# A change to a kernel

A Trainium2 kernel in Tile for eight cores. Each change is traced through the code before it is run; then its result is given, and at the end why.

## The reference

~~~python
import jax, jax.numpy as jnp
from jax import lax
import numpy as np
D_MODEL = 2048
BATCH = 1
SEQ = 1024
DEPTH = 1
GRID_W = 64
NA_HEADS = 8
NA_HEAD_DIM = 128
NA_WIDTH = NA_HEADS * NA_HEAD_DIM
NA_MAX_ROWS = 8
NA_COLS = 16
SG_GROUPS = 8
SG_GROUP_DIM = 128
SG_WIDTH = SG_GROUPS * SG_GROUP_DIM
SG_CHUNK = 128
SPLIT_WIDTHS = (NA_WIDTH, NA_WIDTH, NA_WIDTH, NA_WIDTH, SG_WIDTH, SG_WIDTH, SG_WIDTH, D_MODEL, D_MODEL)
N_IN = sum(SPLIT_WIDTHS)
SPLIT_POINTS = tuple(int(s) for s in np.cumsum(SPLIT_WIDTHS)[:-1])
RMS_EPS = 1e-6
LN_EPS = 1e-5
kernel_name = "hybrid_natten_gmlp_encoder"
def rms_norm(x, g):
    xf = x.astype(jnp.float32)
    y = xf * lax.rsqrt(jnp.mean(xf * xf, axis=-1, keepdims=True) + RMS_EPS)
    return (y * g.astype(jnp.float32)).astype(x.dtype)
def layer_norm(x, g, b):
    xf = x.astype(jnp.float32)
    mu = jnp.mean(xf, axis=-1, keepdims=True)
    xc = xf - mu
    var = jnp.mean(xc * xc, axis=-1, keepdims=True)
    y = xc * lax.rsqrt(var + LN_EPS) * g.astype(jnp.float32) + b.astype(jnp.float32)
    return y.astype(x.dtype)
def neighbourhood_attention(q, k, v, rpb, rows):
    kr = min(NA_MAX_ROWS, rows)
    col = jnp.arange(GRID_W)
    col_start = jnp.clip(col - NA_COLS // 2, 0, GRID_W - NA_COLS)
    col_idx = col_start[:, None] + jnp.arange(NA_COLS)[None, :]
    dc = col_idx - col[:, None] + (NA_COLS - 1)
    rpb_c = rpb[:, :, dc]
    scale = NA_HEAD_DIM ** -0.5
    b = q.shape[0]
    def one_row(r):
        rs = jnp.clip(r - kr // 2, 0, rows - kr)
        k_rows = lax.dynamic_slice_in_dim(k, rs, kr, axis=1)
        v_rows = lax.dynamic_slice_in_dim(v, rs, kr, axis=1)
        k_win = k_rows[:, :, col_idx]
        v_win = v_rows[:, :, col_idx]
        q_r = lax.dynamic_index_in_dim(q, r, axis=1, keepdims=False)
        dr = rs + jnp.arange(kr) - r + (NA_MAX_ROWS - 1)
        bias = rpb_c[:, dr].transpose(0, 2, 1, 3)
        s = jnp.einsum('bqhd,bkqchd->bhqkc', q_r, k_win).astype(jnp.float32) * scale
        s = s + bias[None].astype(jnp.float32)
        p = jax.nn.softmax(s.reshape(b, NA_HEADS, GRID_W, kr * NA_COLS), axis=-1)
        p = p.reshape(s.shape).astype(v.dtype)
        return jnp.einsum('bhqkc,bkqchd->bqhd', p, v_win)
    out = lax.map(one_row, jnp.arange(rows))
    return out.transpose(1, 0, 2, 3, 4)
def spatial_gating(u, v, ln_g, ln_b, w_s, b_s):
    b, t, _ = v.shape
    v = layer_norm(v, ln_g, ln_b)
    vc = v.reshape(b, t // SG_CHUNK, SG_CHUNK, SG_GROUPS, SG_GROUP_DIM)
    s = jnp.einsum('gst,bntgc->bnsgc', w_s, vc) + b_s.T[None, None, :, :, None]
    return u * s.reshape(b, t, SG_WIDTH)
def hybrid_layer(x, pre_g, post_g, w_in, rpb, ln_g, ln_b, w_s, b_s, w_pa, w_pb, w_out):
    b, t, _ = x.shape
    rows = t // GRID_W
    h = rms_norm(x, pre_g)
    proj = jnp.einsum('btd,dn->btn', h, w_in)
    q, k, v, z_a, u, vs, z_b, g_a, g_b = jnp.split(proj, SPLIT_POINTS, axis=-1)
    grid = (b, rows, GRID_W, NA_HEADS, NA_HEAD_DIM)
    y_a = neighbourhood_attention(q.reshape(grid), k.reshape(grid), v.reshape(grid), rpb, rows)
    y_a = y_a.reshape(b, t, NA_WIDTH) * jax.nn.silu(z_a)
    y_b = spatial_gating(u, vs, ln_g, ln_b, w_s, b_s) * jax.nn.silu(z_b)
    merged = (jax.nn.sigmoid(g_a) * jnp.einsum('btc,cd->btd', y_a, w_pa)
              + jax.nn.sigmoid(g_b) * jnp.einsum('btc,cd->btd', y_b, w_pb))
    out = jnp.einsum('btd,de->bte', merged, w_out)
    return x + rms_norm(out, post_g)
def setup_float32(seed: int = 0) -> dict:
    key = jax.random.key(0)
    ks = jax.random.split(key, 14)
    f32 = jnp.float32
    n = lambda k, shape: jax.random.normal(k, shape, f32)
    return {
        "x": n(ks[0], (BATCH, SEQ, D_MODEL)),
        "pre_norm_g": 1.0 + 0.02 * n(ks[1], (DEPTH, D_MODEL)),
        "post_norm_g": 1.0 + 0.02 * n(ks[2], (DEPTH, D_MODEL)),
        "w_in": n(ks[3], (DEPTH, D_MODEL, N_IN)) * D_MODEL ** -0.5,
        "na_rpb": 0.1 * n(ks[4], (DEPTH, NA_HEADS, 2 * NA_MAX_ROWS - 1, 2 * NA_COLS - 1)),
        "sg_ln_g": 1.0 + 0.02 * n(ks[5], (DEPTH, SG_WIDTH)),
        "sg_ln_b": 0.02 * n(ks[6], (DEPTH, SG_WIDTH)),
        "sg_w": n(ks[7], (DEPTH, SG_GROUPS, SG_CHUNK, SG_CHUNK)) * SG_CHUNK ** -0.5,
        "sg_b": 1.0 + 0.02 * n(ks[8], (DEPTH, SG_GROUPS, SG_CHUNK)),
        "w_proj_a": n(ks[9], (DEPTH, NA_WIDTH, D_MODEL)) * NA_WIDTH ** -0.5,
        "w_proj_b": n(ks[10], (DEPTH, SG_WIDTH, D_MODEL)) * SG_WIDTH ** -0.5,
        "w_out": n(ks[11], (DEPTH, D_MODEL, D_MODEL)) * D_MODEL ** -0.5,
    }
def reference_float32(x, pre_norm_g, post_norm_g, w_in, na_rpb, sg_ln_g, sg_ln_b, sg_w, sg_b,
              w_proj_a, w_proj_b, w_out):
    for l in range(DEPTH):
        x = hybrid_layer(x, pre_norm_g[l], post_norm_g[l], w_in[l], na_rpb[l], sg_ln_g[l],
                         sg_ln_b[l], sg_w[l], sg_b[l], w_proj_a[l], w_proj_b[l], w_out[l])
    return x
_first_inputs = setup_float32
def setup_float32(seed=0):
    import zlib
    import numpy as np
    out = dict(_first_inputs(seed))
    spreads = {}
    factors = {'post_norm_g': 31.014,
     'na_rpb': 107.651,
     'sg_ln_g': 95.514,
     'sg_ln_b': 92.795,
     'sg_b': 109.005,
     'w_proj_a': 3.451}
    for name, (base, spread) in spreads.items():
        noise = np.random.default_rng([zlib.crc32(name.encode()), seed]).standard_normal(out[name].shape)
        drawn = base * np.exp(spread * noise) if base else spread * noise
        out[name] = __import__('jax').numpy.asarray(drawn.astype(out[name].dtype))
    for name, factor in factors.items():
        out[name] = (out[name] * factor).astype(out[name].dtype)
    return out
_narrow_inputs = setup_float32
def setup_float32(seed=0):
    out = dict(_narrow_inputs(seed))
    wider = {'post_norm_g': 3.11, 'sg_ln_g': 4.63, 'sg_ln_b': 4.63, 'sg_b': 4.63}
    for name, times in wider.items():
        mean = out[name].mean()
        out[name] = (mean + times * (out[name] - mean)).astype(out[name].dtype)
    return out
_drawn_inputs = setup_float32
def setup_float32(seed=0):
    import zlib
    import numpy as np
    out = dict(_drawn_inputs(seed))
    spreads = {}
    factors = {}
    for name, (base, spread) in spreads.items():
        noise = np.random.default_rng([zlib.crc32(name.encode()), seed]).standard_normal(out[name].shape)
        drawn = base * np.exp(spread * noise) if base else spread * noise
        out[name] = __import__('jax').numpy.asarray(drawn.astype(out[name].dtype))
    for name, factor in factors.items():
        out[name] = (out[name] * factor).astype(out[name].dtype)
    return out
def setup_inputs():
    return {k: jnp.asarray(v).astype(jnp.bfloat16) for k, v in setup_float32(0).items()}
def reference(**inputs):
    out = reference_float32(**{k: v.astype(jnp.float32) for k, v in inputs.items()})
    return jax.tree.map(lambda v: v.astype(jnp.bfloat16), out)
~~~

## The kernel

This version passes the check below.

~~~python
from concourse import bass, mybir
from concourse.libnrt import PhysicalAddress
from concourse.replica_groups import get_dma_mask_from_physical, logical_to_physical_core_id
F32 = mybir.dt.float32
BF = mybir.dt.bfloat16
ALU = mybir.AluOpType
ACT = mybir.ActivationFunctionType
AX = mybir.AxisListType
GROUPS = [list(range(8))]
NEG = -1.0e30
REST = {mybir.EngineType.PE, mybir.EngineType.DVE, mybir.EngineType.Activation, mybir.EngineType.Pool}
ALL8 = ("core_a", "core_b", "hbm")
def input_shard_spec():
    return {
        "x": (None, ALL8, None),
        "post_norm_g": (None, ALL8),
        "na_rpb": (None, ALL8, None, None),
        "sg_ln_g": (None, ALL8),
        "sg_ln_b": (None, ALL8),
        "sg_w": (None, ALL8, None, None),
        "sg_b": (None, ALL8, None),
        "w_proj_a": (None, None, ALL8),
        "w_proj_b": (None, None, ALL8),
        "w_out": (None, None, ALL8),
    }
def kernel(tc, ins, outs):
    nc = tc.nc
    V, S, P, T, D = nc.vector, nc.scalar, nc.gpsimd, nc.tensor, nc.sync
    out = outs[0][0]
    x = ins["x"][0]
    w_in = ins["w_in"][0]
    from contextlib import ExitStack
    with ExitStack() as es:
        es.enter_context(tc.manual_schedule(engines={mybir.EngineType.SP}))
        cst = es.enter_context(tc.sbuf_pool(name="cst", bufs=1))
        wts = es.enter_context(tc.sbuf_pool(name="wts", bufs=1))
        act = es.enter_context(tc.sbuf_pool(name="act", bufs=1))
        shr = es.enter_context(tc.sbuf_pool(name="shr", bufs=1))
        hT = [shr.tile([128, 4096], BF, name=f"hT{p}", tag=f"hm{p}") for p in range(4)]
        rsr = shr.tile([128, 8, 129], F32, name="rsr")
        sta = shr.tile([128, 8, 8, 6], F32, name="sta")
        ya = [shr.tile([128, 8, 512], BF, name=f"ya{h}") for h in range(2)]
        yb = [shr.tile([128, 8, 512], BF, name=f"yb{h}") for h in range(2)]
        PIECES = [(0, 1), (1, 1), (2, 2), (4, 2), (6, 2), (8, 4), (12, 4)]
        def hpiece(i):
            k0, n = PIECES[i]
            return hT[k0 // 4][:, 1024 * (k0 % 4):1024 * (k0 % 4 + n)].rearrange("p (r f) -> p r f", r=8)
        def hblk(k, t0, n):
            i = max(j for j in range(7) if PIECES[j][0] <= k)
            c = 128 * (k - PIECES[i][0])
            return hpiece(i)[:, t0:t0 + n, c:c + 128]
        mg0 = [shr.tile([128, 4096], BF, name=f"mg0{b}") for b in range(2)]
        ogc = [shr.tile([128, 8, 256], BF, name=f"og{n}", tag=f"og{n}") for n in range(3)]
        st_a = shr.tile([128, 3, 8, 1], F32, name="st_a")
        xs = shr.tile([128, 8, 256], BF, name="xs")
        shared1 = [t[:] for t in hT + mg0 + ogc] + [rsr[:], sta[:], st_a[:], xs[:]] + [t[:] for t in ya + yb]
        vrows = nc.dram_tensor("v_rows", [1024, 128], BF)
        vgrps = nc.dram_tensor("v_groups", [8, 16, 8, 128], BF)
        tabd = nc.dram_tensor("rpb_table", [128, 384], BF)
        scr = nc.dram_tensor("rpb_rows", [26, 497], BF)
        with tc.collective(replica_groups=GROUPS, shared_outs=shared1, sems=23) as cc:
            sem = list(cc.sems)
            def gather(dst, src, i, pat):
                inc = cc.remote_dma_broadcast_einops(dst, src, remote_sem=sem[i], repeat=pat)
                cc.wait_inc(sem[i], inc, acquire=[dst])
            with tc.psum_pool(name="ps0", bufs=1) as ps0, tc.manual_schedule(engines=REST):
                st = act.tile([16, 128], BF, name="st", tag="ptb", bufs=2)
                xo = act.tile([128, 2048], BF, name="xo")
                for a, b in ((0, 512), (512, 1024), (1024, 2048)):
                    D.dma_start(out=xo[:, a:b], in_=x[:, a:b])
                    if a == 0:
                        D.dma_start(out=st[:], in_=ins["pre_norm_g"][0].rearrange("(a b) -> a b", b=128))
                pida = S.partition_id()
                pid = D.partition_id()
                w1 = [wts.tile([128, 4, 4, 128], BF, name=f"w1_{p}", tag=f"w1_{p}") for p in range(4)]
                def load_w1(k0, n, eng, pid, parts, eng2=None, pid2=None):
                    rows = w_in[128 * k0:128 * (k0 + n), :]
                    w = w1[k0 // 4][:, k0 % 4:k0 % 4 + n]
                    for i in parts:
                        c = 128 * pid + (5120 if i == 3 else 1024 * i)
                        eng.dma_start(out=w[:, :, i, :], in_=rows[:, bass.ds(c, 128)].rearrange("(k p) n -> p k n", p=128))
                    if n <= 2:
                        for k in range(n):
                            if eng2 is not None and k == n - 1:
                                eng, pid = eng2, pid2
                            eng.dma_start(out=w[:, k, 0:3, :],
                                          in_=rows[128 * k:128 * k + 128, bass.ds(pid * 128, 3072)].rearrange(
                                              "p (s n) -> p s n", n=1024)[:, :, 0:128])
                ident = cst.tile([128, 128], BF, name="ident")
                P.memset(ident[:], 0.0)
                P.affine_select(out=ident[:], in_=ident[:], pattern=[[-1, 128]], compare_op=ALU.not_equal,
                                fill=1.0, base=0, channel_multiplier=1)
                pidp = P.partition_id()
                zero = act.tile([128, 512], BF, name="zero", tag="pr", bufs=2)
                V.memset(zero[:], 0.0)
                ones = cst.tile([128, 128], BF, name="ones")
                V.memset(ones[:], 1.0)
                eps = cst.tile([128, 1], F32, name="eps")
                V.memset(eps[:], 1e-6)
                j1 = cst.tile([128, 1], F32, name="j1")
                S.activation(j1[:], eps[:], ACT.Sqrt)
                load_w1(0, 1, S, pida, (3,))
                mhalf = cst.tile([128, 8], F32, name="mhalf")
                V.memset(mhalf[:], -0.5)
                gT = cst.tile([128, 17], F32, name="gT")
                wT = cst.tile([128, 128], BF, name="wT")
                Tc = cst.tile([128, 128], F32, name="Tc")
                warm = ps0.tile([128, 512], F32, name="warm")
                def spin(n):
                    for _ in range(n):
                        T.matmul(warm[:], lhsT=zero[:, 0:128], rhs=zero[:], start=True, stop=True)
                spin(4)
                stp = ps0.tile([128, 16], BF, name="stp")
                T.transpose(stp[:], st[:], ident[0:16, 0:16])
                V.tensor_copy(gT[:, 0:16], stp[:])
                sq = act.tile([128, 2048], BF, name="sq", tag="ot")
                ss = act.tile([128, 4], F32, name="ss")
                ms = act.tile([128, 2], F32, name="ms")
                rmsg = act.tile([128, 129], F32, name="rmsg", tag="os")
                dg = act.tile([128, 2, 128], BF, name="dg", tag="pn", bufs=2)
                for i, (k0, n) in enumerate(PIECES):
                    tp = ps0.tile([128, 4, 128], BF, name="tp", bufs=3)
                    for b in range(n):
                        T.transpose(tp[:, b, :], xo[:, 128 * (k0 + b):128 * (k0 + b) + 128], ident[:])
                    h_ = act.tile([128, n, 128], BF, name=f"hs{i}", tag=f"hs{i - 1}" if i else "hsa")
                    V.tensor_tensor(h_[:], tp[:, 0:n, :], gT[:, k0:k0 + n].unsqueeze(2).to_broadcast([128, n, 128]),
                                    ALU.mult)
                    gather(hpiece(i), h_[:].rearrange("p a b -> p (a b)"), i if i < 6 else 22,
                           "R p f -> S p R f")
                    if i >= 2:
                        spin((1, 1, 0, 0, 1)[i - 2])
                    if i == 0:
                        P.memset(w1[0][0:1, 1:2, :, 0:1], 0.0)
                        load_w1(1, 1, D, pid, (3,), S, pida)
                        for i in range(3):
                            S.activation(sq[:, 512 * i:512 * i + 512], xo[:, 512 * i:512 * i + 512], ACT.Square,
                                         accum_out=ss[:, i:i + 1])
                    elif 1 <= i <= 3:
                        load_w1(*PIECES[i + 1], P, pidp, (3,))
                    elif i == 4:
                        load_w1(*PIECES[5], P, pidp, (3, 2, 0, 1))
                    elif i == 5:
                        load_w1(*PIECES[6], P, pidp, (3, 2, 0, 1))
                V.tensor_tensor_reduce(out=sq[:, 1536:2048], in0=xo[:, 1536:2048], in1=xo[:, 1536:2048],
                                       scale=1.0, scalar=0.0, op0=ALU.mult, op1=ALU.add, accum_out=ss[:, 3:4])
                V.tensor_reduce(ms[:, 0:1], ss[:], AX.X, ALU.add)
                S.activation(ms[:, 1:2], ms[:, 0:1], ACT.Sqrt, scale=1.0 / 2048, bias=eps[:])
                V.reciprocal(rmsg[:, 128:129], ms[:, 1:2])
                V.tensor_scalar(dg[:, 0, :], ident[:], rmsg[:, 128:129], None, ALU.mult)
                V.scalar_tensor_tensor(dg[:, 1, :], ident[:], rmsg[:, 128:129], dg[:, 0, :], ALU.mult, ALU.subtract)
                wsg = cst.tile([128, 128], BF, name="wsg")
                P.dma_start(out=wsg[:], in_=ins["sg_w"][0, 0])
                bb = cst.tile([128, 128], BF, name="bb")
                P.dma_start(out=bb[:], in_=ins["sg_ln_b"][0].partition_broadcast(128))
                bsg = cst.tile([1, 128], BF, name="bsg")
                P.dma_start(out=bsg[:], in_=ins["sg_b"][0])
                rpb = ins["na_rpb"][0, 0].flatten()
                P.dma_start(out=scr[:, 0:465], in_=rpb.partition_broadcast(26))
                P.dma_start(out=scr[:, 465:497], in_=rpb[0:32].partition_broadcast(26))
                pg = cst.tile([128, 256], BF, name="pg")
                P.dma_start(out=pg[:], in_=ins["post_norm_g"][0].partition_broadcast(128))
                lg = cst.tile([128, 1], BF, name="lg")
                P.dma_start(out=lg[:], in_=ins["sg_ln_g"][0].rearrange("(p o) -> p o", o=1))
                Gr = cst.tile([128, 16, 24], BF, name="Gr")
                D.dma_start(out=tabd[:, :].rearrange("(r c) (a b) -> r (c a) b", c=8, b=24),
                            in_=bass.AP(scr[:, :].tensor, 497 + 7 * 31 + 7, [[466, 16], [31, 128], [1, 24]]))
                wz = [wts.tile([128, 4, 3, 128], BF, name=f"wz_{p}", tag=f"wz_{p}") for p in range(4)]
                def load_wz(i):
                    for p in range(4):
                        D.dma_start(out=wz[p][:, :, i, :],
                                    in_=w_in[512 * p:512 * p + 512, bass.ds(pid * 128 + 1024 * (3, 6, 4)[i], 128)].rearrange(
                                        "(k p) n -> p k n", p=128))
                load_wz(0)
                D.dma_start(out=Gr[:].rearrange("p a b -> p (a b)"), in_=tabd[:, :])
                load_wz(1)
                G = cst.tile([128, 3, 16, 8], BF, name="G")
                Gi = cst.tile([128, 3, 16, 8], BF, name="Gi")
                mrow = cst.tile([128, 16], BF, name="mrow")
                P.memset(mrow[:], 0.0)
                P.affine_select(out=mrow[:, 0:8], in_=mrow[:, 0:8], pattern=[[8, 8]], compare_op=ALU.is_ge,
                                fill=NEG, base=39, channel_multiplier=-1)
                P.affine_select(out=mrow[:, 8:16], in_=mrow[:, 8:16], pattern=[[-8, 8]], compare_op=ALU.is_ge,
                                fill=NEG, base=-40, channel_multiplier=1)
                mct = cst.tile([128, 16, 8], F32, name="mct")
                P.memset(mct[:], NEG)
                P.affine_select(out=mct[:], in_=mct[:], pattern=[[-8, 16], [-1, 8]], compare_op=ALU.is_ge,
                                fill=0.0, base=-1, channel_multiplier=1)
                P.affine_select(out=mct[:], in_=mct[:], pattern=[[8, 16], [0, 8]], compare_op=ALU.is_ge,
                                fill=0.0, base=7, channel_multiplier=-1)
                mcol = cst.tile([128, 2, 8], F32, name="mcol")
                V.tensor_reduce(mcol[:, 0, :], mct[:].rearrange("p r c -> p c r"), AX.X, ALU.add)
                V.tensor_scalar(mcol[:, 1, :], mcol[:, 0, :], -1.0, NEG, ALU.mult, ALU.add)
                V.tensor_tensor(G[:].rearrange("p k r c -> p r k c"), Gr[:].rearrange("p r (k c) -> p r k c", k=3),
                                mrow[:].unsqueeze(2).unsqueeze(3).to_broadcast([128, 16, 3, 8]), ALU.add)
                for i in range(2):
                    V.tensor_tensor(Gi[:, 2 * i], G[:, 2 * i], mcol[:, i, :].unsqueeze(1).to_broadcast([128, 16, 8]), ALU.add)
                V.tensor_copy(Gi[:, 1], G[:, 1])
                V.tensor_copy(gT[:, 16:17], lg[:])
            qT = act.tile([128, 1024], BF, name="qT")
            kT = act.tile([128, 1024], BF, name="kT")
            rsq = act.tile([128, 8, 128], F32, name="rsq", tag="z2a")
            vn0 = act.tile([128, 8, 128], BF, name="vn0")
            vv = act.tile([128, 8, 128], BF, name="vv")
            vsf = act.tile([128, 8, 128], F32, name="vsf", tag="vsf")
            stl = act.tile([128, 8, 6], F32, name="stl")
            with tc.psum_pool(name="ps1", bufs=1, reuse_waits="tile") as ps1:
                pv = [ps1.tile([128, 2, 256], F32, name=f"pv{i}") for i in range(4)]
                pk1 = ps1.tile([128, 512], F32, name="pk1")
                pq = [ps1.tile([128, 512], F32, name=f"pq{h}") for h in range(2)]
                pk = [ps1.tile([128, 512], F32, name="pk0"), pk1]
                with tc.manual_schedule(engines={mybir.EngineType.PE}):
                    def qk_piece(k0, n, groups):
                        for s, h in groups:
                            for k in range(k0, k0 + n):
                                T.matmul((pq, pk)[s][h][:].rearrange("p (a n) -> p a n", a=4),
                                         lhsT=w1[k // 4][:, k % 4, s, :],
                                         rhs=hblk(k, 4 * h, 4), start=(k == 0), stop=(k == 15))
                    def v_piece(k0, n):
                        for t in range(8):
                            for k in range(k0, k0 + n):
                                T.matmul(pv[t // 2][:, t % 2, :], lhsT=hblk(k, t, 1)[:, 0, :],
                                         rhs=w1[k // 4][:, k % 4, 2:4, :],
                                         start=(k == 0 and t % 2 == 0), stop=(k == 15),
                                         skip_group_check=True)
                    qk_piece(0, 1, [(0, 0), (0, 1), (1, 0)])
                    v_piece(0, 1)
                    for k0, n in ((1, 1), (2, 1), (3, 1)) + tuple(PIECES[3:]):
                        v_piece(k0, n)
                        if k0 == 2:
                            for i in range(2):
                                T.matmul(pk1[:, 0:128], lhsT=ones[:], rhs=dg[:, i, :], start=(i == 0), stop=(i == 1))
                            V.tensor_copy(rmsg[:, 0:128], pk1[:, 0:128])
                            gather(rsr[:], rmsg[:], 10, "R p f -> S p R f")
                            inc = cc.remote_dma_broadcast_einops(xs[:], xo[:].rearrange("p (s e) -> p s e", s=8), remote_sem=sem[21],
                                                                 rearrange="R p S e -> S p R e")
                            cc.wait_inc(sem[21], inc, acquire=[xs[:]])
                        qk_piece(k0, n, [(0, 0), (0, 1), (1, 0)])
                        if k0 >= 2:
                            qk_piece(0 if k0 == 2 else k0, 3 if k0 == 2 else n, [(1, 1)])
                V.tensor_scalar(rsq[:], rsr[:, :, 0:128], 128 ** -0.5, None, ALU.mult)
                for i in range(4):
                    for j in range(2):
                        t = 2 * i + j
                        S.mul(vn0[:, t, :], pv[i][:, j, 0:128], rsr[:, t, 128:129])
                        V.bn_stats(stl[:, t, :], pv[i][:, j, 128:256])
                    S.copy(vsf[:, 2 * i:2 * i + 2, :], pv[i][:, :, 128:256])
                D.dma_start(out=vrows[:, :].rearrange("(a p) d -> p a d", p=128), in_=vn0[:])
                D.dma_start(out=vgrps[:, :, :, :].rearrange("g r c d -> r g (c d)"),
                            in_=vrows[:, :].rearrange("(r g c) d -> r g (c d)", g=8, c=8))
                D.dma_start(out=vv[:], in_=vgrps[:, :, :, :].rearrange("g r c d -> (r c) g d"))
                gather(sta[:].rearrange("p a b c -> p a (b c)"), stl[:].rearrange("p b c -> p (b c)"), 11, "R p f -> S p R f")
                for h in range(2):
                    a = slice(4 * h, 4 * h + 4)
                    for s in range(2):
                        qo, ko = (t[:].rearrange("p (g a s c) -> p s a g c", g=8, a=8, s=2)[:, s, a] for t in (qT, kT))
                        qi, ki = (t[h][:].rearrange("p (a s g c) -> p s a g c", a=4, s=2, g=8)[:, s] for t in (pq, pk))
                        ri = rsr[:, a, 0:128].rearrange("p a (s g c) -> p s a g c", s=2, g=8)[:, s]
                        V.tensor_tensor(qo, qi, rsq[:, a].rearrange("p a (s g c) -> p s a g c", s=2, g=8)[:, s], ALU.mult)
                        V.tensor_tensor(ko, ki, ri, ALU.mult)
            load_wz(2)
            wpa = wts.tile([128, 8, 256], BF, name="wpa")
            D.dma_start(out=wpa[:], in_=ins["w_proj_a"][0].rearrange("(k p) n -> p k n", p=128))
            wpb = wts.tile([128, 8, 256], BF, name="wpb")
            D.dma_start(out=wpb[:], in_=ins["w_proj_b"][0].rearrange("(k p) n -> p k n", p=128))
            ps2 = es.enter_context(tc.psum_pool(name="ps2", bufs=1, reuse_waits="tile"))
            def acc_tile():
                return ps2.tile([128, 512], F32, name="acc", tag="acc", bufs=4)
            def proj_in(w, i, width, h):
                ps = acc_tile()
                for k in range(16):
                    p, b = k // 4, k % 4
                    lhsT = w[p][:, b, i, :] if width == 1 else w[p][:, b, 128 * i:128 * i + 128]
                    T.matmul(ps[:].rearrange("p (a n) -> p a n", a=4), lhsT=lhsT, rhs=hblk(k, 4 * h, 4),
                             start=(k == 0), stop=(k == 15))
                return ps
            z2a = act.tile([128, 1024], F32, name="z2a", tag="z2a")
            z2b = act.tile([128, 1024], F32, name="z2b")
            uz = act.tile([128, 1024], F32, name="uz")
            def rsv(h):
                return rsr[:, 4 * h:4 * h + 4, 0:128]
            def r4(ap):
                return ap.rearrange("p (a n) -> p a n", a=4)
            def silu2(dst, ps, h):
                c = slice(512 * h, 512 * h + 512)
                V.scalar_tensor_tensor(r4(dst[:, c]), r4(ps[:]), 0.5, rsv(h), ALU.mult, ALU.mult)
                th = act.tile([128, 512], F32, name="th", tag="th", bufs=2)
                S.activation(th[:], dst[:, c], ACT.Tanh)
                V.scalar_tensor_tensor(dst[:, c], th[:], 1.0, dst[:, c], ALU.add, ALU.mult)
            def attention(g):
                k0 = max(g - 1, 0)
                nb = 3 if 0 < g < 7 else 2
                tab = G[:, 1:3] if g == 0 else G[:, 0:2] if g == 7 else Gi[:]
                n = 128 * nb
                sp = ps2.tile([128, 384], F32, name="sp")
                T.matmul(sp[:, 0:n], lhsT=qT[:, 128 * g:128 * g + 128], rhs=kT[:, 128 * k0:128 * k0 + n],
                         start=True, stop=True)
                sb = act.tile([128, 384], F32, name="sb", tag="sb", bufs=2)
                mx = act.tile([128, 4], F32, name="mx", tag="mx", bufs=2)
                V.tensor_tensor_reduce(out=sb[:, 0:n], in0=sp[:, 0:n], in1=tab.rearrange("p k r c -> p (k r c)"),
                                       scale=1.0, scalar=-3.0e38, op0=ALU.add, op1=ALU.max,
                                       accum_out=mx[:, 0:1])
                V.tensor_scalar(mx[:, 1:2], mx[:, 0:1], -1.0, None, ALU.mult)
                pr = act.tile([128, 384], BF, name="pr", tag="pr", bufs=2)
                S.activation(pr[:, 0:n], sb[:, 0:n], ACT.Exp, bias=mx[:, 1:2], accum_out=mx[:, 2:3])
                V.reciprocal(mx[:, 3:4], mx[:, 2:3])
                pn = act.tile([128, 384], BF, name="pn", tag="pn", bufs=2)
                V.tensor_scalar(pn[:, 0:n], pr[:, 0:n], mx[:, 3:4], None, ALU.mult)
                pt = ps2.tile([128, 384], BF, name="pt")
                for b in range(nb):
                    T.transpose(pt[:, 128 * b:128 * b + 128], pn[:, 128 * b:128 * b + 128], ident[:])
                ptb = act.tile([128, 384], BF, name="ptb", tag="ptb", bufs=2)
                S.copy(ptb[:, 0:n], pt[:, 0:n])
                return k0, nb, ptb
            zas = [proj_in(wz, 0, 1, h) for h in range(2)]
            for h in range(2):
                silu2(z2a, zas[h], h)
            wtp = ps2.tile([128, 128], BF, name="wtp", tag="pt")
            T.transpose(wtp[:], wsg[:], ident[:])
            V.tensor_copy(wT[:], wtp[:])
            tps = ps2.tile([128, 128], F32, name="tps", tag="op", bufs=2)
            T.matmul(tps[:], lhsT=bb[:], rhs=wT[:], start=True, stop=False)
            T.matmul(tps[:], lhsT=ones[0:1, :], rhs=bsg[:], start=False, stop=True)
            V.tensor_copy(Tc[:], tps[:])
            yos = [act.tile([128, 512], BF, name=f"yao{h}", tag=f"hs{1 + h}") for h in range(2)]
            for i in range(2):
                op = ps2.tile([128, 512], F32, name="op", bufs=2)
                for jj in range(4):
                    k0, nb, ptb = attention(4 * i + jj)
                    for b in range(nb):
                        T.matmul(op[:, 128 * jj:128 * jj + 128], lhsT=vv[:, k0 + b, :],
                                 rhs=ptb[:, 128 * b:128 * b + 128], start=(b == 0), stop=(b == nb - 1))
                for h in range(2):
                    zv, yv = (t.rearrange("p (r g c) -> p r g c", r=8, g=8)[:, :, 4 * i:4 * i + 4]
                              for t in (z2a[:, 512 * h:512 * h + 512], yos[h][:]))
                    V.tensor_tensor(yv, op[:].rearrange("p (g r c) -> p r g c", g=4, r=16)[:, 8 * h:8 * h + 8], zv, ALU.mult)
            for h in range(2):
                gather(ya[h][:], yos[h][:], 6 + h, "R p f -> S p R f")
            mv = act.tile([128, 8, 2], F32, name="mv")
            for t in range(8):
                tmp = act.tile([128, 8, 6], F32, name="tmp", tag="tmp", bufs=2)
                V.tensor_copy(tmp[:], sta[:, :, t, :])
                V.bn_aggr(mv[:, t, :], tmp[:].rearrange("p a b -> p (a b)"))
            ve = act.tile([128, 8], F32, name="ve")
            rcol = rsr[:, :, 128]
            V.tensor_tensor(ve[:], mv[:, :, 1], rcol, ALU.mult)
            V.tensor_tensor(ve[:], ve[:], rcol, ALU.mult)
            V.tensor_scalar(ve[:], ve[:], 1e-5, None, ALU.add)
            rl = act.tile([128, 8], F32, name="rl")
            P.tensor_tensor(rl[:], ve[:], mhalf[:], ALU.pow)
            V.tensor_tensor(rl[:], rl[:], rcol, ALU.mult)
            vn = act.tile([128, 8, 128], BF, name="vn")
            for t in range(8):
                V.tensor_scalar(vn[:, t, :], vsf[:, t, :], mv[:, t, 0:1], rl[:, t:t + 1], ALU.subtract, ALU.mult)
            zbs = [proj_in(wz, 1, 1, h) for h in range(2)]
            for h in range(2):
                silu2(z2b, zbs[h], h)
                P.tensor_tensor(r4(z2b[:, 512 * h:512 * h + 512]), r4(z2b[:, 512 * h:512 * h + 512]), rsv(h), ALU.mult)
            us = [proj_in(wz, 2, 1, h) for h in range(2)]
            for h in range(2):
                c = slice(512 * h, 512 * h + 512)
                V.tensor_tensor(uz[:, c], us[h][:], z2b[:, c], ALU.mult)
            for h in range(2):
                c = slice(512 * h, 512 * h + 512)
                gps = ps2.tile([128, 4, 128], F32, name="op", tag="op", bufs=2)
                for t in range(4):
                    T.matmul(gps[:, t, :], lhsT=vn[:, 4 * h + t, :], rhs=wT[:], start=True, stop=True)
                sgv = act.tile([128, 4, 128], F32, name="sgv", tag="th", bufs=2)
                V.scalar_tensor_tensor(sgv[:], gps[:], gT[:, 16:17],
                                       Tc[:].unsqueeze(1).to_broadcast([128, 4, 128]), ALU.mult, ALU.add)
                yo = act.tile([128, 512], BF, name=f"ybo{h}", tag=f"hs{3 + h}")
                V.tensor_tensor(yo[:], sgv[:].rearrange("p a b -> p (a b)"), uz[:, c], ALU.mult)
                gather(yb[h][:], yo[:], 8 + h, "R p f -> S p R f")
            wg = []
            for p in range(4):
                w = wts.tile([128, 4, 512], BF, name=f"wg_{p}", tag=f"w1_{p}")
                rows = w_in[512 * p:512 * p + 512, :]
                for i in range(2):
                    D.dma_start(
                        out=w[:, :, 256 * i:256 * i + 256],
                        in_=rows[:, bass.ds(pid * 256 + 7168 + 2048 * i, 256)].rearrange("(k p) n -> p k n", p=128),
                    )
                wg.append(w)
            wo = []
            for p in range(4):
                w = wts.tile([128, 4, 256], BF, name=f"wo_{p}", tag=f"wz_{p}")
                D.dma_start(out=w[:], in_=ins["w_out"][0][512 * p:512 * p + 512, :].rearrange("(k p) n -> p k n", p=128))
                wo.append(w)
            sg4 = [act.tile([128, 4, 512], BF, name=f"sig{h}", tag=("z2a", "vsf")[h]) for h in range(2)]
            def gate(h, i):
                ps = proj_in(wg, i, 2, h)
                th = act.tile([128, 512], F32, name="th", tag="th", bufs=2)
                V.tensor_tensor(r4(th[:]), r4(ps[:]), rsv(h), ALU.mult)
                S.activation(th[:], th[:], ACT.Tanh, scale=0.5)
                V.tensor_scalar(sg4[h][:, i, :], th[:], 1.0, 0.5, ALU.add, ALU.mult)
            def merge(h, b, send):
                pa = acc_tile()
                for r in range(8):
                    T.matmul(pa[:], lhsT=wpa[:, r, 128 * b:128 * b + 128], rhs=ya[h][:, r, :],
                             start=(r == 0), stop=(r == 7))
                m1 = act.tile([128, 512], F32, name="m1", tag="th", bufs=2)
                V.tensor_tensor(m1[:], pa[:], sg4[h][:, b, :], ALU.mult)
                m2 = act.tile([128, 512], F32, name="m2", tag="sb", bufs=2)
                mo = act.tile([128, 512], BF, name=f"mo{h}{b}", tag=f"hs{1 + 2 * h + b}")
                w = 512 // len(send)
                for i, (dst, sm_) in enumerate(send):
                    c = slice(w * i, w * i + w)
                    pb = acc_tile()
                    for r in range(8):
                        T.matmul(pb[:, 0:w], lhsT=wpb[:, r, 128 * b:128 * b + 128], rhs=yb[h][:, r, c],
                                 start=(r == 0), stop=(r == 7))
                    V.tensor_tensor(m2[:, c], pb[:, 0:w], sg4[h][:, 2 + b, c], ALU.mult)
                    V.tensor_tensor(mo[:, c], m1[:, c], m2[:, c], ALU.add)
                    gather(dst, mo[:, c], sm_, "R p f -> S p R f")
            def r8(ap):
                return ap.rearrange("p (r f) -> p r f", r=8)
            def project(n, mgs):
                po = ps2.tile([128, 256], F32, name="acc", tag="acc", bufs=4)
                for b in range(2):
                    for r in range(8):
                        kb = 2 * r + b
                        T.matmul(po[:], lhsT=mgs[b](r), rhs=wo[kb // 4][:, kb % 4, :],
                                 start=(b == 0 and r == 0), stop=(b == 1 and r == 7))
                return po
            ogf, fin, lsem = {}, [], []
            def ev_a(n, po, st, sm_):
                s1 = act.tile([128, 1], F32, name="s1", tag="s1", bufs=4)
                junk = act.tile([128, 256], BF, name="junk", tag="pr", bufs=2)
                S.activation(junk[:], po[:], ACT.Square, accum_out=s1[:])
                gather(st, s1[:], sm_, "R p f -> S p R f")
                ogf[n] = act.tile([128, 256], F32, name="ogf", tag="ogf", bufs=3)
                V.tensor_tensor(ogf[n][:], po[:], pg[:], ALU.mult)
            def to_first(dst, src, sm_, last):
                for arm in tc.SwitchCoreId([mybir.EngineType.Pool, mybir.EngineType.SP], n=128):
                    r = arm.logical % 8
                    chip = arm.logical - r
                    first = PhysicalAddress.from_phys(logical_to_physical_core_id(chip))
                    cc.remote_dma(dst[:, r, :], src, remote_sem=sem[sm_], pid=first.pnc, routing_id=first.rid,
                                  dma_engine_mask=get_dma_mask_from_physical(arm.pa.phys, first.phys),
                                  local_sem=lsem[0])
                    if last:
                        n = bin(get_dma_mask_from_physical(arm.pa.phys, first.phys)).count("1")
                        cc.wait_inc(lsem[0], n * last, acquire_for_writing=[f[:] for f in fin[-last:]],
                                    block_collective=True)
                    if r == 0:
                        total = sum(bin(get_dma_mask_from_physical(logical_to_physical_core_id(chip + q),
                                                                   first.phys)).count("1") for q in range(8))
                        cc.wait_inc(sem[sm_], total, acquire=[dst])
                        yield
            def ev_b(n, st, on_pool):
                sm = act.tile([128, 3], F32, name="sm", tag="sm", bufs=4)
                V.tensor_reduce(sm[:, 0:1], st[:, :, 0], AX.X, ALU.add)
                if on_pool:
                    V.tensor_scalar(sm[:, 1:2], sm[:, 0:1], 1.0 / 2048, 1e-6, ALU.mult, ALU.add)
                    P.tensor_tensor(sm[:, 2:3], sm[:, 1:2], mhalf[:, 0:1], ALU.pow)
                else:
                    S.activation(sm[:, 1:2], sm[:, 0:1], ACT.Sqrt, scale=1.0 / 2048, bias=eps[:])
                    V.reciprocal(sm[:, 2:3], sm[:, 1:2])
                f = act.tile([128, 256], BF, name="fin", tag="fin", bufs=8)
                fin.append(f)
                V.scalar_tensor_tensor(f[:], ogf[n][:], sm[:, 2:3], xs[:, n, :], ALU.mult, ALU.add)
            def ev_c(n, dst, sm_, last=0):
                for _ in to_first(dst, fin[n][:], sm_, last):
                    D.dma_start(out=out[128 * n:128 * n + 128, :], in_=dst.rearrange("p r e -> p (r e)"))
            def mg0s(n):
                return [lambda r, b=b: r8(mg0[b][:])[:, r, 128 * n:128 * n + 128] for b in range(2)]
            lsem.append(sem[20])
            sta_ap = [st_a[:, n] for n in range(3)]
            with tc.manual_schedule(engines=REST):
                for i in range(4):
                    gate(0, i)
                for b in range(2):
                    merge(0, b, [(r8(mg0[b][:]), 12 + b)])
                gate(1, 0)
                gate(1, 1)
                for n in range(3):
                    po = project(n, mg0s(n))
                    if n:
                        ev_b(n - 1, sta_ap[n - 1], True)
                    ev_a(n, po, sta_ap[n], 14 + n)
                    if n:
                        ev_c(n - 1, ogc[n - 1][:], 17 + n - 1)
                gate(1, 2)
                ev_b(2, sta_ap[2], True)
                ev_c(2, ogc[2][:], 19, 3)
                gate(1, 3)
                junk0 = act.tile([128, 1], F32, name="junk0")
                S.activation(junk0[:], sg4[1][:, 3, 0:1], ACT.Sqrt)
        mg1 = [shr.tile([128, 4096], BF, name=f"mg1{b}", tag=f"hm{b}") for b in range(2)]
        og34 = shr.tile([128, 2, 8, 256], BF, name="og34", tag="hm2")
        og5 = shr.tile([128, 8, 256], BF, name="og5", tag="hm3")
        og67 = [shr.tile([128, 8, 256], BF, name=f"og{n}", tag=f"og{n - 6}") for n in (6, 7)]
        st_b = shr.tile([128, 5, 8, 1], F32, name="st_b")
        with tc.collective(replica_groups=GROUPS, shared_outs=[t[:] for t in mg1 + og67] + [og34[:], og5[:], st_b[:]],
                           sems=14) as cc:
            sem = list(cc.sems)
            lsem[0] = sem[13]
            mg11 = [mg1[1][:, 0:2048], mg1[1][:, 2048:4096]]
            def mg1s(n):
                i = n - 4
                return [lambda r: r8(mg1[0][:])[:, r, 128 * i:128 * i + 128],
                        lambda r: r8(mg11[i // 2])[:, r, 128 * (i % 2):128 * (i % 2) + 128]]
            stb_ap = {n: st_b[:, n - 3] for n in range(3, 8)}
            dsts = {3: og34[:, 0], 4: og34[:, 1], 5: og5[:], 6: og67[0][:], 7: og67[1][:]}
            with tc.manual_schedule(engines=REST):
                merge(1, 0, [(r8(mg1[0][:]), 0)])
                merge(1, 1, [(r8(mg11[0]), 1), (r8(mg11[1]), 2)])
                for n in range(3, 8):
                    po = project(n, mg0s(3) if n == 3 else mg1s(n))
                    if n > 3:
                        ev_b(n - 1, stb_ap[n - 1], False)
                    ev_a(n, po, stb_ap[n], n)
                    if n > 3:
                        ev_c(n - 1, dsts[n - 1], n + 4)
                ev_b(7, stb_ap[7], False)
                ev_c(7, dsts[7], 12, 5)
~~~

## The check

Each version is built for the chip and then run in the instruction-level simulator with its race detector on. The run must end, and the outputs must be finite and agree with the reference within bounds. A version can fail by a data race, a semaphore race, a deadlock, NaN or inf, wrong values, a read of memory that it has not written, or a refusal by the build. The simulator fills memory that was never written with NaN and refuses most reads of bytes that still belong to an earlier tile. Tile gives a tile its slot at its first write; tiles of one tag take their slots in the order in which the code first writes them, while other ready work may be reordered; a deadlock over slots is found when the kernel is built.

## Change 1, to the kernel above

~~~diff
--- before.py
+++ after.py
@@ -41,12 +41,12 @@
         sta = shr.tile([128, 8, 8, 6], F32, name="sta")
         ya = [shr.tile([128, 8, 512], BF, name=f"ya{h}") for h in range(2)]
         yb = [shr.tile([128, 8, 512], BF, name=f"yb{h}") for h in range(2)]
-        PIECES = [(0, 1), (1, 1), (2, 2), (4, 2), (6, 2), (8, 4), (12, 4)]
+        PIECES = [(0, 1), (1, 1), (2, 1), (3, 1), (4, 2), (6, 2), (8, 4), (12, 4)]
         def hpiece(i):
             k0, n = PIECES[i]
             return hT[k0 // 4][:, 1024 * (k0 % 4):1024 * (k0 % 4 + n)].rearrange("p (r f) -> p r f", r=8)
         def hblk(k, t0, n):
-            i = max(j for j in range(7) if PIECES[j][0] <= k)
+            i = max(j for j in range(8) if PIECES[j][0] <= k)
             c = 128 * (k - PIECES[i][0])
             return hpiece(i)[:, t0:t0 + n, c:c + 128]
         mg0 = [shr.tile([128, 4096], BF, name=f"mg0{b}") for b in range(2)]
@@ -58,7 +58,7 @@
         vgrps = nc.dram_tensor("v_groups", [8, 16, 8, 128], BF)
         tabd = nc.dram_tensor("rpb_table", [128, 384], BF)
         scr = nc.dram_tensor("rpb_rows", [26, 497], BF)
-        with tc.collective(replica_groups=GROUPS, shared_outs=shared1, sems=23) as cc:
+        with tc.collective(replica_groups=GROUPS, shared_outs=shared1, sems=24) as cc:
             sem = list(cc.sems)
             def gather(dst, src, i, pat):
                 inc = cc.remote_dma_broadcast_einops(dst, src, remote_sem=sem[i], repeat=pat)
@@ -73,13 +73,13 @@
                 pida = S.partition_id()
                 pid = D.partition_id()
                 w1 = [wts.tile([128, 4, 4, 128], BF, name=f"w1_{p}", tag=f"w1_{p}") for p in range(4)]
-                def load_w1(k0, n, eng, pid, parts, eng2=None, pid2=None):
+                def load_w1(k0, n, eng, pid, parts, rest=True, eng2=None, pid2=None):
                     rows = w_in[128 * k0:128 * (k0 + n), :]
                     w = w1[k0 // 4][:, k0 % 4:k0 % 4 + n]
                     for i in parts:
                         c = 128 * pid + (5120 if i == 3 else 1024 * i)
                         eng.dma_start(out=w[:, :, i, :], in_=rows[:, bass.ds(c, 128)].rearrange("(k p) n -> p k n", p=128))
-                    if n <= 2:
+                    if n <= 2 and rest:
                         for k in range(n):
                             if eng2 is not None and k == n - 1:
                                 eng, pid = eng2, pid2
@@ -125,22 +125,25 @@
                     h_ = act.tile([128, n, 128], BF, name=f"hs{i}", tag=f"hs{i - 1}" if i else "hsa")
                     V.tensor_tensor(h_[:], tp[:, 0:n, :], gT[:, k0:k0 + n].unsqueeze(2).to_broadcast([128, n, 128]),
                                     ALU.mult)
-                    gather(hpiece(i), h_[:].rearrange("p a b -> p (a b)"), i if i < 6 else 22,
+                    gather(hpiece(i), h_[:].rearrange("p a b -> p (a b)"), i if i < 6 else 16 + i,
                            "R p f -> S p R f")
                     if i >= 2:
-                        spin((1, 1, 0, 0, 1)[i - 2])
+                        spin((1, 0, 1, 0, 0, 1)[i - 2])
                     if i == 0:
                         P.memset(w1[0][0:1, 1:2, :, 0:1], 0.0)
-                        load_w1(1, 1, D, pid, (3,), S, pida)
+                        load_w1(1, 1, D, pid, (3,), True, S, pida)
                         for i in range(3):
                             S.activation(sq[:, 512 * i:512 * i + 512], xo[:, 512 * i:512 * i + 512], ACT.Square,
                                          accum_out=ss[:, i:i + 1])
-                    elif 1 <= i <= 3:
+                    elif i == 1:
+                        load_w1(2, 1, P, pidp, (3,))
+                        load_w1(3, 1, P, pidp, (3,), False)
+                    elif i == 2:
+                        load_w1(3, 1, P, pidp, ())
+                    elif i == 3 or i == 4:
                         load_w1(*PIECES[i + 1], P, pidp, (3,))
-                    elif i == 4:
-                        load_w1(*PIECES[5], P, pidp, (3, 2, 0, 1))
-                    elif i == 5:
-                        load_w1(*PIECES[6], P, pidp, (3, 2, 0, 1))
+                    elif i == 5 or i == 6:
+                        load_w1(*PIECES[i + 1], P, pidp, (3, 2, 0, 1))
                 V.tensor_tensor_reduce(out=sq[:, 1536:2048], in0=xo[:, 1536:2048], in1=xo[:, 1536:2048],
                                        scale=1.0, scalar=0.0, op0=ALU.mult, op1=ALU.add, accum_out=ss[:, 3:4])
                 V.tensor_reduce(ms[:, 0:1], ss[:], AX.X, ALU.add)
~~~

### Trace

1. The diff in order.
 - `PIECES` becomes eight entries: (2,2) is split into (2,1) and (3,1). This touches the regions of `hT[0]` behind `hpiece` and every user of `PIECES`.
 - `hblk` searches `range(8)`.
 - The first collective takes `sems=24`.
 - `load_w1` gains a positional `rest=True` before `eng2`, and its short-piece branch needs `n <= 2 and rest`.
 - The piece loop signals on `i if i < 6 else 16 + i`. The spin tuple has six entries. The load calls are redistributed over i = 1..6.
 - Through `enumerate(PIECES)`, tag `hs6` appears and the `h_` sizes under `hs1`..`hs6` change.
 - No hunk touches the PE section in `ps1`, which contains `tuple(PIECES[3:])`.

2. Pieces and addresses. `hpiece(2)` is `hT[0][:, 2048:3072]` and `hpiece(3)` is `hT[0][:, 3072:4096]`, each viewed as r=8, f=128. `hpiece(4)` has k0=4, n=2, so it is `hT[1][:, 0:2048]`; `hpiece(5)` is `hT[1][:, 2048:4096]`; pieces 6 and 7 are all of `hT[2]` and `hT[3]`. `hblk(3, t0, n)` takes j=3, so c=0. `hblk(7, ...)` takes j=5, so c=128. `hblk(15, ...)` takes j=7, so c=384. Each block is read where its gather wrote it.

3. Semaphores. Do two streams share one? Pieces 0..5 use 0..5, piece 6 uses 16+6=22 and piece 7 uses 23. The others in this collective are 6..9 (ya, yb), 10 (rsr), 11 (sta), 12 and 13 (mg0), 14..16 (st_a), 17..19 (ogc), 20 (local) and 21 (xs). All of 0..23 are used once, and `sems=24` covers index 23. No sharing.

4. The weight loads, by hand.
 - k=0: `load_w1(0, 1, S, pida, (3,))` loads slot 3 and, with `rest` true, slots 0:3.
 - i=0: `load_w1(1, 1, D, pid, (3,), True, S, pida)` puts True in `rest`, so `eng2=S` and `pid2=pida` as before.
 - i=1: (2,1) loads slot 3 and slots 0:3 of k=2. (3,1) with False loads only slot 3 of k=3.
 - i=2: `load_w1(3, 1, P, pidp, ())` has an empty parts loop, and the rest branch loads slots 0:3 of k=3.
 - i=3: PIECES[4]=(4,2). i=4: PIECES[5]=(6,2). i=5: PIECES[6]=(8,4) with four parts. i=6: PIECES[7]=(12,4) with four parts.
 
 Every k from 0 to 15 has all four slots written, each once. The queue engine and register match: P with `pidp`. The added DMAs are plain copies from Pool, which is legal.

5. Spin and PSUM in `ps0`. i runs 2..7, so index i-2 runs 0..5 in a six-entry tuple. `tp` stays [128,4,128] BF, 1024 bytes in one bank, with three buffers. `tp[:, 0:n, :]` with n=1 meets `gT[:, k0:k0+1]` broadcast to [128,1,128]. Shapes agree.

6. Tags. `h_` uses hsa, hs0, hs1, ..., hs6. Later users are `yao0`, `yao1` on hs1, hs2; `ybo0`, `ybo1` on hs3, hs4; `mo` on hs1..hs4. These are first written after the corresponding `h_` tile in code order, and `h_` tiles are released once the transpose-piece send is done. hs5 and hs6 have one tenant each. No slot cycle arises.

7. Space: hs6 adds 1024 bytes per partition. In bytes:
 - cst: 5582.
 - wts: 16384 + 12288 + 8192 = 36864.
 - shr: hT 32768, rsr 4128, sta 1536, ya and yb 32768, mg0 16384, ogc 12288, xs 4096, st_a and st_b 256, total 104224.
 - act: about 63292, with the hs tags at 256 + 256 + 6·1024 = 6656, `fin` 4096, `th` 4096, `sb` 4096 and `ogf` 3072 among them.
 
 The sum is 209962. The Trainium skill's SBUF page gives about 208 KiB usable, 212992 bytes. About 3000 bytes remain; padding some twenty small tiles to 32 bytes costs roughly 500. It fits.

8. The PE loop, which the diff leaves as is: `for k0, n in ((1, 1), (2, 1), (3, 1)) + tuple(PIECES[3:]):`. Which pieces does the slice now give? Before, `PIECES[3]` was (4,2), so the trips were 1, 2, 3, 4-5, 6-7, 8-11, 12-15. Now `PIECES[3]` is (3,1). The trips are (1,1), (2,1), (3,1), (3,1), (4,2), (6,2), (8,4), (12,4). The pair (3,1) occurs twice.

9. What does the repeat do? `v_piece(3, 1)` issues, for t = 0..7, a matmul into `pv[t // 2][:, t % 2, :]` with `start=(k == 0 and t % 2 == 0)`, false at k=3. `qk_piece(3, 1, [(0, 0), (0, 1), (1, 0)])` and, since k0 >= 2, `qk_piece(3, 1, [(1, 1)])` use `start=(k == 0)`, false too. The PSUM page of the Trainium skill states that a matmul without `first_mm` adds where the written bit is set. The bits were set by the earlier trips: k=0 for q, k0 and v, and the `qk_piece(0, 3, [(1, 1)])` of trip k0=2 for `pk1`. So the second trip adds the k=3 product again.

10. Could anything hide or cancel it? Evacuation reads `pq`, `pk` and `pv` directly, scaling by `rsr`, which comes from the squares of `x` and is not doubled. The `k0 == 2` block with `rsr` and `xs` still runs once, so no gather is duplicated. Operands on the second trip are already landed and unchanged, so there is no race, unwritten read or hang. The group's stop comes at k=15 as before.

11. Size of the error. q, k, v and vs become the true projection plus one extra block of 128 of 2048 terms. With independent terms the extra part has relative size sqrt(128/2048) = 0.25. The gating layer norm rescales vs but does not remove a perturbation in another direction. Attention values carry the 25 percent straight into `y_a`, and q, k shift scores as well. The final rms norm preserves direction errors, and `post_norm_g` is scaled by 31, so the normalized branch dominates the residual x. The difference is far beyond bf16 rounding.

12. Remaining uses of `PIECES`: `load_w1(*PIECES[i + 1], ...)` was walked in step 4; `proj_in` uses `hblk` with k = 0..15 once each, so z, u and gates are right.

13. Weighing. Addresses, semaphores, loads, tags and space all close. The only fault is block k=3 accumulated twice into q, k, v and vs, certain on every schedule and finite. The forecast is a run that ends with finite outputs outside the bounds.

Verdict before the run: it gives wrong values (chance of passing: 2 in 100).

### Result

The version gave wrong values.

~~~text
AssertionError: relative error 1.475767e-01 > 2e-2
assert 0.1475767454748382 < 0.02
~~~

## Trying a fix

Steps 8 and 9 found it: `tuple(PIECES[3:])` now begins with (3, 1), which the literal `((1, 1), (2, 1), (3, 1))` already holds, so block k=3 is added twice to `pq`, `pk` and `pv`. That gives the relative error 1.475767e-01 against 2e-2. The slice has to start at (4, 2), which is `PIECES[4]`.

~~~diff
--- before.py
+++ after.py
@@ -228,5 +228,5 @@
                     qk_piece(0, 1, [(0, 0), (0, 1), (1, 0)])
                     v_piece(0, 1)
-                    for k0, n in ((1, 1), (2, 1), (3, 1)) + tuple(PIECES[3:]):
+                    for k0, n in ((1, 1), (2, 1), (3, 1)) + tuple(PIECES[4:]):
                         v_piece(k0, n)
                         if k0 == 2:
~~~

The trips become 1, 2, 3, 4-5, 6-7, 8-11 and 12-15, so each k enters every accumulator once, and the stop still comes at k=15. The patch adds no tile, semaphore or DMA. The remaining risk is a fault that the wrong values hid; the failing run already built and ended with its eight pieces, 24 semaphores and split weight loads, which leaves little room for one. Chance of passing: 95 in 100.

The patched version passed the check.

The pass confirms that the repeated trip for k=3 was the whole fault, and that no second one lay behind it for this check; the patched version was not run on a chip. Starting the tail at `PIECES[4:]` cures the accumulation itself. It gives up no part of the change: the eight pieces, 24 semaphores and split weight loads stay. The printed code shows no other slice of `PIECES` to mend.

## Why change 1 failed

The deciding rule is on the PSUM page of the Trainium skill: a matmul without `first_mm` adds where the written bit is set. By that rule a chip would also compute the doubled block (not run). In the first kernel the same line was right because `PIECES[3]` was `(4, 2)` there, just past the three blocks that the literal names.

The trace in hindsight. The forecast was right. Step 8 decided it, by expanding the slice into trips, and step 9 tied the repeat to `start` being false.

Step 7's "cst: 5582" holds on a recount. The printed tiles are 256 for each of `ident`, `ones`, `wT`, `wsg`, `bb` and `bsg`, 512 each for `Tc`, `pg` and `mct`, 768 each for `Gr`, `G` and `Gi`, and 4, 4, 32, 68, 2, 32 and 64 for the small ones, 5582 without padding.

One detail of step 1 is false: it says that the `h_` sizes under `hs1`..`hs6` change, but under `hs3` (n = 2) and `hs5` (n = 4) they are as before. Nothing later rests on it. Step 10 says that evacuation scales `pq`, `pk` and `pv` by `rsr`; that does not hold for the vs half of `pv`, which `V.bn_stats` and `S.copy(vsf[...])` take unscaled, its scale coming later through `rl`. That does not hide the doubled block either.

Step 7's act total, "about 63292", is given without its full list. Both runs settle the space doubt in its favour: the failing version was built and ran to a comparison, and the patched version, with the same tiles, passed. Step 11's 25 percent is an estimate for the projections, not for the output.

To carry over. When a change splits or adds entries in a list of pieces, expand every slice and index of that list, including ones the diff leaves alone, and check that each contraction block is accumulated exactly once.
